# A change to a kernel

A Trainium2 kernel in raw Bass. Each change is traced through the code before it is run; then its result is given, and at the end why.

## The inputs

From the reference program:

~~~python
D_MODEL = 1024
BATCH = 1
SEQ = 1024
DEPTH = 1
D_MIX = D_MODEL
D_HGRN = D_MIX // 2
D_CONV = D_MIX - D_HGRN
HGRN_HEAD_DIM = 128
HGRN_HEADS = D_HGRN // HGRN_HEAD_DIM
CHUNK = 64
CONV_WIDTH = 31
CONV_PAD = CONV_WIDTH // 2
N_IN = 5 * D_HGRN + 2 * D_CONV
PEER_HEADS = 8
PEER_KEYS = 128
PEER_EXPERTS = PEER_KEYS * PEER_KEYS
PEER_TOPK = 16
PEER_DKEY = 256
PEER_HALF = PEER_DKEY // 2
PEER_BLOCK = 128
EPS = 1e-6
kernel_name = 'hgrn2_conformer_peer_hybrid_encoder'
_drawn_inputs = setup_inputs
def setup_inputs(seed: int = 0) -> dict:
    key = jax.random.key(seed)
    ks = jax.random.split(key, 24)
    nrm = jax.random.normal
    f32 = jnp.float32
    Dm = D_MODEL
    return {
        'x': nrm(ks[0], (BATCH, SEQ, Dm), f32),
        'c': nrm(ks[1], (BATCH, Dm), f32),
        'ada_w': nrm(ks[2], (DEPTH, Dm, 6 * Dm), f32) * (0.5 * Dm ** -0.5),
        'ada_b': nrm(ks[3], (DEPTH, 6 * Dm), f32) * 0.02,
        'norm_mix_g': 1.0 + 0.05 * nrm(ks[4], (DEPTH, Dm), f32),
        'w_in': nrm(ks[5], (DEPTH, Dm, N_IN), f32) * Dm ** -0.5,
        'lb_gamma_fwd': 0.1 * nrm(ks[6], (DEPTH + 1, D_HGRN), f32),
        'lb_gamma_bwd': 0.1 * nrm(ks[7], (DEPTH + 1, D_HGRN), f32),
        'hgrn_norm_g': 1.0 + 0.05 * nrm(ks[8], (DEPTH, D_HGRN), f32),
        'conv_w': nrm(ks[9], (DEPTH, CONV_WIDTH, D_CONV), f32) * CONV_WIDTH ** -0.5,
        'conv_b': 0.02 * nrm(ks[10], (DEPTH, D_CONV), f32),
        'conv_ln_g': 1.0 + 0.05 * nrm(ks[11], (DEPTH, D_CONV), f32),
        'conv_ln_b': 0.02 * nrm(ks[12], (DEPTH, D_CONV), f32),
        'w_out': nrm(ks[13], (DEPTH, D_MIX, Dm), f32) * D_MIX ** -0.5,
        'norm_ffn_g': 1.0 + 0.05 * nrm(ks[14], (DEPTH, Dm), f32),
        'peer_wq': nrm(ks[15], (DEPTH, Dm, PEER_HEADS * PEER_DKEY), f32) * Dm ** -0.5,
        'peer_keys1': nrm(ks[16], (DEPTH, PEER_KEYS, PEER_HALF), f32) * PEER_HALF ** -0.5,
        'peer_keys2': nrm(ks[17], (DEPTH, PEER_KEYS, PEER_HALF), f32) * PEER_HALF ** -0.5,
        'peer_u': nrm(ks[18], (DEPTH, PEER_EXPERTS, Dm), f32) * Dm ** -0.5,
        'peer_v': nrm(ks[19], (DEPTH, PEER_EXPERTS, Dm), f32),
        'final_ada_w': nrm(ks[20], (Dm, 2 * Dm), f32) * (0.5 * Dm ** -0.5),
        'final_ada_b': 0.02 * nrm(ks[21], (2 * Dm,), f32),
        'final_norm_g': 1.0 + 0.05 * nrm(ks[22], (Dm,), f32),
    }
def setup_inputs(seed=0):
    import zlib
    import numpy as np
    out = dict(_drawn_inputs(seed))
    spreads = {}
    factors = {'norm_mix_g': 2.798,
     'lb_gamma_fwd': 8.0,
     'lb_gamma_bwd': 8.0,
     'hgrn_norm_g': 3.813,
     'conv_b': 16.163,
     'conv_ln_g': 11.946,
     'conv_ln_b': 29.683,
     'norm_ffn_g': 3.073}
    for name, (base, spread) in spreads.items():
        noise = np.random.default_rng([zlib.crc32(name.encode()), seed]).standard_normal(out[name].shape)
        drawn = base * np.exp(spread * noise) if base else spread * noise
        out[name] = __import__('jax').numpy.asarray(drawn.astype(out[name].dtype))
    for name, factor in factors.items():
        out[name] = (out[name] * factor).astype(out[name].dtype)
    return out
~~~

## The kernel

This version passes the check below. Parts that the changes do not touch are left out, as marked.

~~~python
from contextlib import ExitStack
import numpy as np
import concourse.bass as bass
from concourse import mybir
F32 = mybir.dt.float32
BF16 = mybir.dt.bfloat16
F32R = mybir.dt.float32r
U32 = mybir.dt.uint32
I32 = mybir.dt.int32
ALU = mybir.AluOpType
ACT = mybir.ActivationFunctionType
AX = mybir.AxisListType
P = 128
T = 1024
D = 1024
DC = D // P
HALF = 512
HEADS = 4
CHUNK = 64
NCH = T // CHUNK
CONV_W = 31
PAD = CONV_W // 2
CONV_C = 4
# ... lines 24 to 33 left out
NB = T // P
# ... lines 35 to 44 left out
KB = 1024
BASE = 16512
R0 = BASE
F0 = BASE + 128 * KB
C0 = F0 + 72 * KB
# ... lines 50 to 54 left out
def constants(nc, m, io, sem):
    dma = sem("cols_in")
    with nc.Block() as block:
# ... lines 58 to 63 left out
        def _(pool):
            pool.memset(m.ones[:, :], 1.0)
            pool.memset(m.ident[:, :], 0.0)
# ... lines 67 to 70 left out
            pool.affine_select(out=m.ident[:, :], in_=m.ident[:, :], compare_op=ALU.not_equal, fill=1.0,
# ... lines 72 to 80 left out
            pool.tensor_copy(m.turn[:, :], m.ident[:, :])
            pool.drain()
def step1(nc, m, io, sem):
    at = m.at
    x = at("s1_x", [P, DC, T], F32, F0)
    ada = at("s1_ada", [P, 2, DC, D], F32, R0 + 64 * KB)
    acc = at("s1_acc", [P, 2, D], F32, F0 + 62 * KB)
    sq = at("s1_sq", [P, 2, T], F32, F0 + 32 * KB)
    r = at("s1_r", [P, T], F32, F0 + 48 * KB)
    raw = at("s1_raw", [P, 2, T], F32, F0 + 40 * KB)
    LO_POOL = 3
    lbt = at("s1_lbt", [P, 8, HEADS], F32, F0 + 61 * KB)
    col = m.col
    ctx = ExitStack()
    with ctx:
        ps_mod = ctx.enter_context(nc.psum_tensor("s1_mod", [P, 2 * DC], F32))
        ps_ss = ctx.enter_context(nc.psum_tensor("s1_ss", [P, T], F32))
# ... lines 98 to 105 left out
        def _(sp):
            for k in range(DC):
                sp.dma_start(x[:, k, :], io["xT"][k]).then_inc(x_in[k], 16)
            for n in range(4):
                v, ks = n // 2, slice(n % 2 * 4, n % 2 * 4 + 4)
# ... lines 111 to 115 left out
        def _(act):
# ... lines 117 to 127 left out
            for n in range(2):
                act.wait_ge(w_in[n], 16)
                act.activation(m.w_hi[n][:, :, :].rearrange("p k m -> p (k m)"), raw[:, n, :], ACT.Copy)\
                    .then_inc(w_rounded, 1)
            for k in range(DC):
                act.wait_ge(y_ready, k + 1)
                act.activation(m.hn_hi[:, k, :], x[:, k, :], ACT.Copy).then_inc(hi_ready, 1)
        @block.gpsimd
        def _(pool):
            pool.wait_ge(r_ready, 1)
            for k in range(DC):
                pool.tensor_tensor(x[:, k, :], x[:, k, :], r[:, :], ALU.mult).then_inc(xn_ready, 1)
# ... lines 140 to 147 left out
        def _(pe):
            for k in range(DC):
                pe.wait_ge(sq_ready, k + 1)
                for h in range(2):
                    mm = pe.matmul(ps_ss[:, h * HALF:(h + 1) * HALF], m.ones[:, :],
                                   sq[:, k % 2, h * HALF:(h + 1) * HALF], start=(k == 0), stop=(k == DC - 1))
                mm.then_inc(sq_used, 1)
# ... lines 155 to 163 left out
        def _(dve):
            def accumulate(v):
                for k in range(DC):
                    if k % 4 == 0:
                        dve.wait_ge(ada_in[2 * v + k // 4], 16)
                    if k == 0:
                        dve.tensor_scalar(acc[:, v, :], ada[:, v, k, :], m.cact[:, k:k + 1], None, ALU.mult)
                    else:
                        dve.scalar_tensor_tensor(acc[:, v, :], ada[:, v, k, :], m.cact[:, k:k + 1], acc[:, v, :],
                                                 ALU.mult, ALU.add)
# ... lines 174 to 186 left out
            dve.tensor_scalar(r[:, :], ps_ss[:, :], 1.0 / D, EPS, ALU.mult, ALU.add)
# ... lines 188 to 191 left out
            for d in range(2):
                dve.tensor_tensor(lbt[:, d, :], lbt[:, 4 + 2 * d, :], lbt[:, 5 + 2 * d, :], ALU.add)
# ... lines 194 to 196 left out
            for d in range(2):
                dve.tensor_tensor(m.lb[:, d, :], lbt[:, 4 + 2 * d, :], lbt[:, 2 + d, :], ALU.mult)
            dve.drain()
            dve.tensor_scalar(m.omlb[:, :, :], m.lb[:, :, :], -1.0, 1.0, ALU.mult, ALU.add)
            dve.wait_ge(mod_ready, 1)
            dve.tensor_tensor(m.mods[:, 0:2, :], ps_mod[:, :].rearrange("p (v k) -> p v k", v=2),
                              col("mod_b")[:, 0:2 * DC].rearrange("p (v k) -> p v k", v=2), ALU.add)
            dve.drain()
            dve.scalar_tensor_tensor(m.mods[:, 1, :], m.mods[:, 1, :], 1.0, col("g_mix"), ALU.add, ALU.mult)
# ... lines 206 to 209 left out
            for k in range(DC):
                dve.wait_ge(xn_ready, k + 1)
                dve.tensor_scalar(x[:, k, :], x[:, k, :], m.mods[:, 1, k:k + 1],
                                  m.mods[:, 0, k:k + 1], ALU.mult, ALU.add).then_inc(y_ready, 1)
                if 2 <= k < DC - LO_POOL + 2:
                    remainder(k - 2)
class Weights:
# ... lines 217 to 229 left out
    def round(self, act, pair, s):
        act.wait_ge(self.arrived[s], pair * 16 + 16)
        act.wait_ge(self.used, pair * 2 + s + 1)
        act.activation(self.hi[s][:, :, :], self.raw[s][:, :, :], ACT.Copy).then_inc(self.rounded, 1)
# ... lines 234 to 239 left out
def project(pe, out, w_hi, w_lo, x_hi, x_lo, ks=range(DC)):
    for k in ks:
        for h in range(2):
            c = slice(h * HALF, (h + 1) * HALF)
            pe.matmul(out[:, c], w_hi[:, k, :], x_hi[:, k, c], start=(k == 0), stop=False)
            pe.matmul(out[:, c], w_hi[:, k, :], x_lo[:, k, c], start=False, stop=False)
        for h in range(2):
            c = slice(h * HALF, (h + 1) * HALF)
            mm = pe.matmul(out[:, c], w_lo[:, k, :], x_hi[:, k, c], start=False, stop=(k == DC - 1))
    return mm
def head_inputs(m):
    h, W = Mem(), 4 * KB
    h.low = [m.at(f"head_low{d}", [P, T], F32, F0 + W * d) for d in range(2)]
    h.kk = [m.at(f"head_k{d}", [P, T], F32, F0 + W * (2 + d)) for d in range(2)]
    h.q, h.vT = (m.at(f"head_{n}", [P, T], F32, F0 + W * k) for n, k in (("q", 4), ("vT", 5)))
    return h
def step2(nc, m, io, sem):
    at, col = m.at, m.col
    A_SLOTS, A_PER = 3, 12
    head0 = m.head
    f = F0 + 28 * KB
# ... lines 261 to 267 left out
    e = R0 + 80 * KB
# ... lines 269 to 273 left out
    with ctx:
        w = Weights(m, sem, "s2w", f + 30 * KB)
        ps = [ctx.enter_context(nc.psum_tensor(f"s2_ps{s}", [P, T], F32)) for s in range(2)]
        ps_mu = ctx.enter_context(nc.psum_tensor("s2_mu", [P, T], F32))
        ps_var = ctx.enter_context(nc.psum_tensor("s2_var", [P, T], F32))
# ... lines 279 to 306 left out
        def _(act):
# ... lines 308 to 311 left out
            def scale_rows(c, items):
                for i in items:
                    if i == 0:
                        act.activation(ccol[:, :], m.cact[:, bass.ds(c * 2, 2)], ACT.Copy)
# ... lines 316 to 318 left out
                    act.activation(prod[:, i % 2, :], ada[:, i % A_SLOTS, :], ACT.Copy,
                                   scale=ccol[:, i // 6:i // 6 + 1])
                    act.drain().then_inc(prod_ready, 1)
                    act.sem_inc(ada_used, 1)
            def take(n):
                act.wait_ge(w.used, H0 + n + 3)
                src = ps[n % 2][:, :]
                if n < 2:
                    act.activation(head0.low[n][:, :], src, ACT.Sigmoid)
                    act.activation(head0.kk[n][:, :], src, ACT.Sigmoid, scale=-1.0)
                elif n == 2:
                    act.activation(head0.q[:, :], src, ACT.Silu)
                else:
                    act.activation(head0.vT[:, :], src, ACT.Copy)
# ... lines 333 to 359 left out
            for c in range(CONV_C):
                act.wait_ge(xr, c + 1)
                lg, lb = COL["ln_g"][0] + c, COL["ln_b"][0] + c
                act.activation(acc[:, c, :], acc[:, c, :], ACT.Silu, scale=m.cols[:, lg:lg + 1],
# ... lines 364 to 368 left out
        def _(pool):
# ... lines 370 to 373 left out
            def add_rows(c, items):
                for i in items:
# ... lines 376 to 378 left out
                    pool.tensor_tensor(vec[:, i % 6, :], vec[:, i % 6, :], prod[:, i % 2, :], ALU.add)\
# ... lines 380 to 390 left out
        def _(pe):
# ... lines 392 to 408 left out
            for c in range(CONV_C):
                pe.wait_ge(conv_done, c + 1)
                for h in range(2):
                    mm = pe.matmul(ps_mu[:, h * HALF:(h + 1) * HALF], m.ones[:, :],
                                   acc[:, c, h * HALF:(h + 1) * HALF], start=(c == 0), stop=(c == CONV_C - 1))
            mm.then_inc(mu_ready, 1)
            for c in range(CONV_C):
                pe.wait_ge(sq_ready, c + 1)
                for h in range(2):
                    mm = pe.matmul(ps_var[:, h * HALF:(h + 1) * HALF], m.ones[:, :],
                                   sq[c % 2][:, h * HALF:(h + 1) * HALF], start=(c == 0), stop=(c == CONV_C - 1))
                mm.then_inc(sq_used, 1)
            pe.drain().then_inc(var_ready, 1)
            pe.wait_ge(vec_ready, 1)
            for v in range(6):
                for c in range(DC):
                    mm = pe.matmul(ps_mu[:, v * DC + c:v * DC + c + 1], vec[:, v, c * P:(c + 1) * P], m.ones[:, 0:1],
# ... lines 426 to 428 left out
        def _(dve):
# ... lines 430 to 433 left out
            with dve.Fori(0, CONV_C) as c:
# ... lines 435 to 438 left out
                dve.tensor_tensor(hp[:, PAD:PAD + T], ps[1][:, :], sig[:, :], ALU.mult).then_inc(glu_done, 1)
                dve.drain()
                dve.tensor_scalar(work[:, :], hp[:, 0:T], tap[:, 0:1], tap[:, CONV_W:CONV_W + 1], ALU.mult, ALU.add)
                for k in range(1, CONV_W):
                    dve.drain()
                    dst = work[:, :] if k < CONV_W - 1 else acc[:, bass.ds(c, 1), :].rearrange("p a t -> p (a t)")
                    dve.scalar_tensor_tensor(dst, hp[:, k:k + T], tap[:, k:k + 1], work[:, :], ALU.mult, ALU.add)
                dve.drain().then_inc(conv_done, 1)
            dve.wait_ge(mu_ready, 1)
            for c in range(CONV_C):
                dve.scalar_tensor_tensor(acc[:, c, :], ps_mu[:, :], -1.0 / DCONV, acc[:, c, :], ALU.mult, ALU.add)
                dve.drain().then_inc(d_ready, 1)
            dve.wait_ge(var_ready, 1)
            dve.tensor_scalar(r[:, :], ps_var[:, :], 1.0 / DCONV, EPS, ALU.mult, ALU.add)
# ... lines 453 to 455 left out
            for c in range(CONV_C):
                dve.tensor_tensor(acc[:, c, :], acc[:, c, :], r[:, :], ALU.mult).then_inc(xr, 1)
            dve.wait_ge(mod_ready, 1)
            dve.tensor_tensor(m.mods[:, 2:8, :], ps_mu[:, 0:6 * DC].rearrange("p (v k) -> p v k", v=6),
                              col("mod_b")[:, 2 * DC:].rearrange("p (v k) -> p v k", v=6), ALU.add)
            dve.drain()
            for v, g in ((4, "g_ffn"), (7, "g_fin")):
                dve.scalar_tensor_tensor(m.mods[:, v, :], m.mods[:, v, :], 1.0, col(g), ALU.add, ALU.mult)
            dve.drain()
def step3(nc, m, io, sem):
    at = m.at
    W = 4 * KB
    f = [F0 + n * W for n in range(18)]
    low, kk, q, vT = m.head.low, m.head.kk, m.head.q, m.head.vT
    vtok = at("s3_vtok", [P, NB, P], F32, f[7])
# ... lines 471 to 475 left out
    e = R0 + 80 * KB
    state = [at(f"s3_state{d}", [P, NCH, P], F32, e + 8 * KB * d) for d in range(2)]
    st = [at(f"s3_st{d}", [P, NB, P], F32, e + 16 * KB + W * d) for d in range(2)]
    kt = [at(f"s3_kt{d}", [P, NB, P], F32, e + 24 * KB + W * d) for d in range(2)]
# ... lines 480 to 484 left out
    with ctx:
        w = Weights(m, sem, "s3w", e + 33 * KB)
        ps = [ctx.enter_context(nc.psum_tensor(f"s3_ps{s}", [P, T], F32)) for s in range(2)]
        po = ctx.enter_context(nc.psum_tensor("s3_po", [P, T], F32))
        pm = [ctx.enter_context(nc.psum_tensor(f"s3_pm{s}", [P, HALF], F32)) for s in range(2)]
# ... lines 490 to 506 left out
        def allowed(quad, d):
            t0 = quad // 2 * CHUNK + (quad % 2 * 32 if d == 0 else 0)
            t1 = quad // 2 * CHUNK + (CHUNK if d == 0 else quad % 2 * 32 + 32)
            return slice(32 * quad, 32 * quad + 32), t0, t1
# ... lines 511 to 514 left out
        FROM_DRAM = [HEADS + c for c in range(CONV_C)] + list(range(HEADS - 1))
        raw = [x[:, :, :].rearrange("p k m -> p (k m)") for x in w.raw]
        def tile_of(kind, h):
            return HEAD_TILES.index((kind, h)) - MADE
        @block.sync
        def _(sp):
# ... lines 521 to 525 left out
            for i, k in enumerate(FROM_DRAM):
# ... lines 527 to 534 left out
        def _(pool):
# ... lines 536 to 545 left out
            for i, k in enumerate(FROM_DRAM + [HEADS - 1]):
# ... lines 547 to 550 left out
        def _(pe):
            def project_part(kind, h, ks):
                n = tile_of(kind, h)
# ... lines 554 to 557 left out
                mm = project(pe, ps[n % 2], w.hi[n % 2], w.lo[n % 2], m.hn_hi, m.hn_lo, ks)
                if DC - 1 in ks:
                    mm.then_inc(w.used, 1)
            def project_tiles(h, *kinds):
                for kind in kinds:
                    project_part(kind, h, range(DC))
            def recurrence(h):
                count = [0, 0]
                def batch(i, make):
# ... lines 567 to 570 left out
                    for j in range(4):
                        mm = make(pm[b][:, j * P:(j + 1) * P], j)
                    mm.then_inc(pm_ready[b], 1)
# ... lines 574 to 577 left out
                for b in range(NB):
                    mm = pe.transpose(po[:, b * P:(b + 1) * P], vT[:, b * P:(b + 1) * P], m.ident[:, :])
                mm.then_inc(v_turned, 1)
                for d in range(2):
                    pe.wait_ge(ku_ready[d], h + 1)
                    for half in range(2):
                        batch(half, lambda out, j: pe.transpose(
                            out, ku[d][:, (4 * half + j) * P:(4 * half + j + 1) * P], m.ident[:, :]))
                for d in range(2):
                    pe.wait_ge(factors[d], h + 1)
                    for half in range(2):
                        def scores(out, j):
                            c = (4 * half + j) * P
                            for quad in range(4):
                                rows, t0, t1 = allowed(quad, d)
                                mm = pe.matmul(out[rows, t0:t1], kr[d][:, c + 32 * quad:c + 32 * quad + 32],
                                               qr[d][:, c + t0:c + t1], start=True, stop=True)
                            return mm
# ... lines 596 to 599 left out
                for part in range(4):
                    for odd in range(2):
                        def products(out, j):
                            d = j // 2
                            n, c = place(part, d, odd, j % 2)
                            rows = slice(odd * CHUNK, (odd + 1) * CHUNK)
# ... lines 606 to 610 left out
                for b in range(NB):
                    c = slice(b * P, (b + 1) * P)
                    pe.matmul(po[:, c], vtok[:, b, :], st[0][:, b, :], start=True, stop=False)
                    pe.matmul(po[:, c], vtok[:, b, :], st[1][:, b, :], start=False, stop=False)
                    for n in (2 * b, 2 * b + 1):
                        t = slice(n * CHUNK, (n + 1) * CHUNK)
                        pe.matmul(po[:, t], state[0][:, n, :], qe[0][:, t], start=False, stop=False)
                        mm = pe.matmul(po[:, t], state[1][:, NCH - 1 - n, :], qe[1][:, t], start=False, stop=(n % 2 == 1))
                mm.then_inc(o_ready, 1)
            def sums(h):
                pe.wait_ge(sq_ready, h + 1)
                for b in range(2):
                    pe.matmul(pm[b][:, :], m.ones[:, :], sq[:, b * HALF:(b + 1) * HALF],
# ... lines 624 to 637 left out
        def _(act):
# ... lines 639 to 641 left out
            def forget(h, d):
# ... lines 643 to 647 left out
                act.activation(kk[d][:, :], ps[n % 2][:, :], ACT.Sigmoid, scale=-1.0)
# ... lines 649 to 660 left out
            def value(h):
# ... lines 662 to 665 left out
                act.activation(vT[:, :], ps[n % 2][:, :], ACT.Copy)
# ... lines 667 to 678 left out
            def power(h, d):
# ... lines 680 to 682 left out
                act.activation(kr[d][:, :], qr[d][:, :], ACT.Exp, scale=-1.0)
# ... lines 684 to 692 left out
            def logs(h):
                for d in range(2):
                    act.activation(low[d][:, :], low[d][:, :], ACT.Ln, scale=m.omlb[:, d, h:h + 1],
# ... lines 696 to 702 left out
            for h in range(HEADS):
# ... lines 704 to 709 left out
                act.activation(vtok[:, :, :], po[:, :].rearrange("p (b v) -> p b v", b=NB), ACT.Copy)
# ... lines 711 to 713 left out
                for d in range(2):
                    for half in range(2):
                        act.wait_ge(pm_ready[half], 9 * h + d + 1)
                        act.activation(kt[d][:, 4 * half:4 * half + 4, :],
                                       pm[half][:, :].rearrange("p (b v) -> p b v", b=4), ACT.Copy)
# ... lines 719 to 727 left out
                if not nxt:
                    act.wait_ge(w.used, NT + 2)
                    for i, k in enumerate(FROM_DRAM):
                        act.wait_ge(w.arrived[i % 2], 16 * (NT // 2 + i // 2 + 2))
                        act.activation(m.hn_hi[:, k, :], raw[i % 2], ACT.Copy).then_inc(mix_hi, 1)
# ... lines 733 to 743 left out
            act.activation(m.hn_hi[:, HEADS - 1, :], o[:, :], ACT.Copy).then_inc(mix_hi, 1)
            act.wait_ge(stored, 16 * (HEADS - 1))
        @block.vector
        def _(dve):
            chunks = lambda ap: ap.rearrange("p (n c) -> p n c", c=CHUNK)
            def prepare(h):
                for d in range(2):
                    mid, last = (CHUNK // 2 - 1, CHUNK - 1) if d == 0 else (CHUNK // 2, 0)
                    dve.wait_ge(k_ready[d], h + 1)
                    dve.tensor_scalar(kk[d][:, :], kk[d][:, :], m.omlb[:, d, h:h + 1], None, ALU.mult)
# ... lines 754 to 758 left out
                    dve.tensor_tensor_scan(rev(qe[d][:, :], d), reset[:, :], rev(low[d][:, :], d), 0.0,
                                           ALU.mult, ALU.add)
# ... lines 761 to 766 left out
            def finish(h):
# ... lines 768 to 771 left out
                dve.tensor_tensor(o[:, :], o[:, :], r[:, :], ALU.mult)
                dve.drain()
                gain = COL["g_hgrn"][0] + h
                dve.scalar_tensor_tensor(o[:, :], o[:, :], m.cols[:, gain:gain + 1], g[:, :], ALU.mult, ALU.mult)
                dve.drain().then_inc(done, 1)
            prepare(0)
            for h in range(HEADS):
                dve.wait_ge(q_ready, h + 1)
                for d in range(2):
                    dve.wait_ge(ku_power[d], h + 1)
                    dve.tensor_tensor(ku[d][:, :], ku[d][:, :], kk[d][:, :], ALU.mult).then_inc(ku_ready[d], 1)
                    dve.wait_ge(powers[d], h + 1)
                    dve.tensor_tensor(kr[d][:, :], kr[d][:, :], kk[d][:, :], ALU.mult)
                    dve.tensor_tensor(qr[d][:, :], qr[d][:, :], q[:, :], ALU.mult)
                    dve.tensor_tensor(qe[d][:, :], qe[d][:, :], q[:, :], ALU.mult)
# ... lines 787 to 798 left out
                for part in range(4):
                    for odd in range(2):
                        dve.wait_ge(pm_ready[odd], 9 * h + 5 + part)
                    for j in range(4):
                        for d in range(2):
                            n = 4 * part + j
                            c = NCH - 1 - n if d else n
                            if n < NCH - 1:
                                slot = 2 * d + j // 2
                                dve.scalar_tensor_tensor(state[d][:, n + 1, :], state[d][:, n, :], dec[:, d, c:c + 1],
                                                         pm[c % 2][:, slot * P:(slot + 1) * P], ALU.mult, ALU.add)
# ... lines 810 to 819 left out
                for b in range(2):
                    dve.wait_ge(pm_ready[b], 9 * h + 9)
                    dve.tensor_scalar(r[:, b * HALF:(b + 1) * HALF], pm[b][:, :], 1.0 / P, EPS, ALU.mult, ALU.add)
                    dve.drain().then_inc(pm_used[b], 1)
            finish(HEADS - 1)
def step4(nc, m, io, sem):
    at = m.at
    h1 = at("s4_h1", [P, DC, T], F32, F0)
    x = at("s4_x", [P, 2, T], F32, F0 + 40 * KB)
    sq = at("s4_sq", [P, 2, T], F32, F0 + 56 * KB)
    r = at("s4_r", [P, T], F32, F0 + 64 * KB)
    ctx = ExitStack()
    with ctx:
        w = Weights(m, sem, "s4w", F0 + 48 * KB)
        ps = [ctx.enter_context(nc.psum_tensor(f"s4_ps{s}", [P, T], F32)) for s in range(2)]
        ps_ss = ctx.enter_context(nc.psum_tensor("s4_ss", [P, T], F32))
# ... lines 836 to 853 left out
        def _(act):
# ... lines 855 to 862 left out
            for k in range(DC):
                act.wait_ge(xn_ready, k + 1)
                act.activation(h1[:, k, :], h1[:, k, :], ACT.Identity, scale=m.mods[:, 4, k:k + 1],
                               bias=m.mods[:, 3, k:k + 1])
                act.drain()
                act.activation(m.hn_hi[:, k, :], h1[:, k, :], ACT.Copy).then_inc(y_hi, 1)
# ... lines 869 to 878 left out
        def _(pe):
            def sums(k):
                pe.wait_ge(sq_ready, k + 1)
                for h in range(2):
                    mm = pe.matmul(ps_ss[:, h * HALF:(h + 1) * HALF], m.ones[:, :],
                                   sq[:, k % 2, h * HALF:(h + 1) * HALF], start=(k == 0), stop=(k == DC - 1))
                mm.then_inc(sq_used, 1)
# ... lines 886 to 896 left out
        def _(dve):
            for k in range(DC):
                dve.wait_ge(w.used, k + 3)
                dve.wait_ge(x_in[k % 2], 16 * (k // 2 + 1))
                dve.scalar_tensor_tensor(h1[:, k, :], ps[k % 2][:, :], m.mods[:, 2, k:k + 1], x[:, k % 2, :],
                                         ALU.mult, ALU.add).then_inc(h1_ready, 1)
            dve.wait_ge(ss_ready, 1)
            dve.tensor_scalar(r[:, :], ps_ss[:, :], 1.0 / D, EPS, ALU.mult, ALU.add)
# ... lines 905 to 908 left out
            for k in range(DC):
                dve.tensor_tensor(h1[:, k, :], h1[:, k, :], r[:, :], ALU.mult).then_inc(xn_ready, 1)
# ... lines 911 to 913 left out
def step5(nc, m, io, sem):
    at = m.at
    q = [at(f"s5_q{s}", [P, T], F32, F0 + s * 4 * KB) for s in range(2)]
    sc = at("s5_sc", [P, 2, NB, KEYS], F32, F0 + 8 * KB)
    ctx = ExitStack()
    with ctx:
        w = Weights(m, sem, "s5w", F0 + 16 * KB)
        ps = [ctx.enter_context(nc.psum_tensor(f"s5_ps{s}", [P, T], F32)) for s in range(2)]
        pk = [ctx.enter_context(nc.psum_tensor(f"s5_pk{s}", [P, T], F32)) for s in range(2)]
# ... lines 923 to 935 left out
        def scores(pe, h, s):
            pe.wait_ge(q_ready, h * 2 + s + 3)
            pe.wait_ge(sc_taken, h * 2 + s + 1)
            for b in range(NB):
                mm = pe.matmul(pk[s][:, b * P:(b + 1) * P], q[s][:, b * P:(b + 1) * P], m.keysT[:, s, :],
                               start=True, stop=True)
            mm.then_inc(sc_made, 1)
# ... lines 943 to 955 left out
        def _(act):
            def query(h, s, again=True):
# ... lines 958 to 960 left out
                act.activation(q[s][:, :], ps[s][:, :], ACT.Copy).then_inc(q_ready, 1)
            def store(h, s):
                act.wait_ge(sc_taken, h * 2 + s + 3)
                act.dma_start(m.scores[:, :, bass.ds(h * 2 + s, 1), :].rearrange("b p c k -> p (b c) k"),
                              sc[:, s, :, :]).then_inc(stored[s], 16)
            query(0, 0, again=False)
            w.round(act, 1, 0)
            query(0, 1, again=False)
            w.round(act, 1, 1)
            store(0, 0)
            store(0, 1)
            with act.Fori(1, PH - 1) as h:
                query(h, 0)
                w.round(act, h + 1, 0)
                query(h, 1)
                w.round(act, h + 1, 1)
                store(h, 0)
                store(h, 1)
            for s in range(2):
                query(PH - 1, s)
            for s in range(2):
                store(PH - 1, s)
            for s in range(2):
                act.wait_ge(stored[s], 16 * PH)
        @block.vector
        def _(dve):
            dve.sem_inc(sc_taken, 2)
            for h in range(PH):
                for s in range(2):
                    dve.wait_ge(sc_made, h * 2 + s + 1)
                    if h:
                        dve.wait_ge(stored[s], h * 16)
                    dve.tensor_copy(sc[:, s, :, :], pk[s][:, :].rearrange("p (b k) -> p b k", b=NB))\
                       .then_inc(sc_taken, 1)
                dve.drain()
                for part in range(3):
                    m.picks.part(dve, h, part, sc[:, :, 0, :])
class Picks:
    def __init__(self, m, at):
        def buffer(name, shape, dt=F32):
            t = m.at(f"pk_{name}", shape, dt, self.end)
            self.end += -(-int(np.prod(shape[1:])) * 4 // 32) * 32
            return t
        self.end = at
        self.val = buffer("val", [P, 2 * PH, TOPK])
        self.key = buffer("key", [P, 2 * PH, TOPK], U32)
        self.rep = [buffer(f"rep{s}", [P, KEYS]) for s in range(2)]
        self.cand = buffer("cand", [P, TOPK, TOPK])
        self.cand2 = buffer("cand2", [P, TOPK, TOPK])
        self.best = buffer("best", [P, PH, TOPK])
        self.place = buffer("place", [P, PH, TOPK], U32)
    def part(self, dve, h, part, sc):
        (self.best8, self.next8, self.best_sums)[part](dve, h, sc)
    def best8(self, dve, h, sc):
        for n in (2 * h, 2 * h + 1):
            dve.max(out=self.val[:, n, 0:8], in_=sc[:, n % 2, :])
        dve.drain()
        for n in (2 * h, 2 * h + 1):
            dve.max_index(self.key[:, n, 0:8], self.val[:, n, 0:8], sc[:, n % 2, :])
            dve.match_replace(out=self.rep[n % 2][:, :], in_to_replace=self.val[:, n, 0:8], in_values=sc[:, n % 2, :],
                              imm_value=LOWEST)
        dve.drain()
    def next8(self, dve, h, sc):
        for n in (2 * h, 2 * h + 1):
            dve.max(out=self.val[:, n, 8:16], in_=self.rep[n % 2][:, :])
        dve.drain()
        for n in (2 * h, 2 * h + 1):
            dve.max_index(self.key[:, n, 8:16], self.val[:, n, 8:16], self.rep[n % 2][:, :])
        dve.tensor_tensor(self.cand[:, :, :], self.val[:, 2 * h, :].unsqueeze(2).broadcast_to([P, TOPK, TOPK]),
                          self.val[:, 2 * h + 1, :].unsqueeze(1).broadcast_to([P, TOPK, TOPK]), ALU.add)
        dve.drain()
    def best_sums(self, dve, h, sc):
        flat = [x[:, :, :].rearrange("p a b -> p (a b)") for x in (self.cand, self.cand2)]
        dve.max(out=self.best[:, h, 0:8], in_=flat[0])
        dve.drain()
        dve.max_index(self.place[:, h, 0:8], self.best[:, h, 0:8], flat[0])
        dve.match_replace(out=flat[1], in_to_replace=self.best[:, h, 0:8], in_values=flat[0], imm_value=LOWEST)
        dve.drain()
        dve.max(out=self.best[:, h, 8:16], in_=flat[1])
        dve.drain()
        dve.max_index(self.place[:, h, 8:16], self.best[:, h, 8:16], flat[1])
        dve.drain()
def step6(nc, m, io, sem):
# ... lines 1044 to 1049 stand in the diff
    eq = at("s6_eq", [P, P, TOPK], BF16, F0 + 56 * KB)
    ytok = at("s6_ytok", [P, D], F32, F0 + 60 * KB)
    end = m.picks.end
    def small(name, shape, dt=F32):
        nonlocal end
        t = at(f"s6_{name}", shape, dt, end)
        end += -(-int(np.prod(shape[1:])) * (2 if dt == BF16 else 4) // 32) * 32
        return t
    picks = m.picks
    key, best, place = picks.key, picks.best, picks.place
    keyf = small("keyf", [P, 2 * PH, TOPK], BF16)
    half = [small(f"half{s}", [P, P], U32) for s in range(2)]
    halff = [small(f"halff{s}", [P, P], BF16) for s in range(2)]
    count = small("count", [P, TOPK], BF16)
    found = small("found", [P, 2, P])
    norm = small("norm", [P, 2, PH])
    share = [small(f"share{s}", [P, P]) for s in range(3)]
# ... lines 1067 to 1080 stand in the diff
        h_made, gelu_done = sem("s6_h_made"), sem("s6_gelu_done")
        y_taken, y_turned, y_out = sem("s6_y_taken"), sem("s6_y_turned"), sem("s6_y_out")
        h1_in = sem("s6_h1_in")
        block = ctx.enter_context(nc.Block())
        def order():
            for j in range(P):
                yield "u", 0, j
            for b in range(NB - 1):
                for j in range(AHEAD):
                    yield "u", b + 1, j
                for j in range(P):
                    if j + AHEAD < P:
                        yield "u", b + 1, j + AHEAD
                    yield "v", b, j
# ... lines 1095 to 1100 stand in the diff
                sp.wait_ge(sc_used, b)
                sp.dma_start(sc[:, :, :], m.scores[b]).then_inc(sc_in, 16)
            sp.wait_ge(h_made, NB)
            sp.dma_start(m.h1_back[:, :, :], m.h1.rearrange("k p t -> p k t")).then_inc(h1_in, 16)
# ... lines 1105 to 1115 stand in the diff
        @block.tensor
        def _(pe):
# ... lines 1118 to 1124 stand in the diff
                    mm = pe.matmul(ph[b % 2][:, d], m.hn_lo[:, k, t], m.turn[:, :], start=False, stop=True)
                mm.then_inc(h_made, 1)
            def turn_y(b):
                pe.wait_ge(y_taken, b + 1)
                if b:
                    pe.wait_ge(y_out, b)
# ... lines 1131 to 1166 stand in the diff
            weights = lambda b: share[b % 3][:, :].rearrange("p (h j) -> p h j", h=PH)
# ... lines 1168 to 1175 stand in the diff
                dve.tensor_copy(keyf[:, :, :], key[:, :, :])
                dve.drain().then_inc(ex_in, 1)
                for s in range(2):
                    dve.tensor_copy(halff[s][:, :], half[s][:, :])
                dve.drain()
            def ranked_key(s, part):
                if part == 0:
                    dve.tensor_tensor(eq[:, :, :], halff[s][:, :].unsqueeze(2).broadcast_to([P, P, TOPK]),
                                      count[:, :].unsqueeze(1).broadcast_to([P, P, TOPK]), ALU.is_equal)
                elif part == 1:
                    ranked = keyf[:, :, :].rearrange("p (h s) a -> p h s a", s=2)[:, :, s, :].unsqueeze(2)
                    dve.tensor_tensor(eq4, eq4, ranked.broadcast_to([P, PH, TOPK, TOPK]), ALU.mult)
                else:
                    dve.tensor_reduce(found[:, s, :], eq[:, :, :], AX.X, ALU.add)
                dve.drain()
            def rows(b):
                dve.scalar_tensor_tensor(row[b % 3][:, :], found[:, 0, :], float(KEYS), found[:, 1, :],
                                         ALU.mult, ALU.add).then_inc(row_ready, 1)
            def normalise(b):
                dve.wait_ge(ex_out, b + 1)
                dve.tensor_reduce(norm[:, 0, :], weights(b), AX.X, ALU.add)
                dve.drain()
                dve.reciprocal(norm[:, 1, :], norm[:, 0, :])
                dve.drain()
                dve.tensor_tensor(weights(b), weights(b), norm[:, 1, :].unsqueeze(2).broadcast_to([P, PH, TOPK]), ALU.mult)
                dve.drain()
            def ranking(b, x):
                if x < 3 * PH:
                    if x == 0:
                        dve.wait_ge(sc_in, 16 * b)
                    picks.part(dve, x // 3, x % 3, sc[:, x // 3 * 2:x // 3 * 2 + 2, :])
                elif x == 24:
                    dve.drain().then_inc(sc_used, 1)
                    places(b)
                elif x < 31:
                    ranked_key((x - 25) // 3, (x - 25) % 3)
                else:
                    rows(b)
                    normalise(b)
            def take_u(b, j):
                n = number["u", b, j]
                dve.wait_ge(landed[n % SLOTS], 16 * (n // SLOTS + 1))
                if j == 0:
# ... lines 1219 to 1242 stand in the diff
                ranking(0, x)
            for j in range(P):
# ... lines 1245 to 1260 stand in the diff
    sq = at("s8_sq", [P, 2, T], F32, R0 + 32 * KB)
    r = at("s8_r", [P, T], F32, R0 + 40 * KB)
    ctx = ExitStack()
    with ctx:
        ps_ss = ctx.enter_context(nc.psum_tensor("s8_ss", [P, T], F32))
        h2_ready, sq_ready, sq_used, ss_ready, inv, root, xn_ready, done, stored = (
            sem(f"s8_{n}") for n in ("h2", "sqr", "squ", "ss", "inv", "root", "xn", "done", "st"))
        block = ctx.enter_context(nc.Block())
        @block.sync
        def _(sp):
            for k in range(DC):
                sp.wait_ge(done, k + 1)
                sp.dma_start(io["out"][k], y[:, k, :]).then_inc(stored, 16)
            sp.wait_ge(stored, 16 * DC)
        @block.scalar
        def _(act):
            for k in range(DC):
                act.wait_ge(h2_ready, k + 1)
                if k >= 2:
                    act.wait_ge(sq_used, k - 1)
                act.activation(sq[:, k % 2, :], y[:, k, :], ACT.Square).then_inc(sq_ready, 1)
            act.wait_ge(inv, 1)
            act.activation(r[:, :], r[:, :], ACT.Sqrt).then_inc(root, 1)
            for k in range(DC):
                act.wait_ge(xn_ready, k + 1)
                act.activation(y[:, k, :], y[:, k, :], ACT.Identity, scale=m.mods[:, 7, k:k + 1],
                               bias=m.mods[:, 6, k:k + 1]).then_inc(done, 1)
        @block.tensor
        def _(pe):
            for k in range(DC):
                pe.wait_ge(sq_ready, k + 1)
                for h in range(2):
                    mm = pe.matmul(ps_ss[:, h * HALF:(h + 1) * HALF], m.ones[:, :],
                                   sq[:, k % 2, h * HALF:(h + 1) * HALF], start=(k == 0), stop=(k == DC - 1))
                mm.then_inc(sq_used, 1)
            pe.drain().then_inc(ss_ready, 1)
        @block.vector
        def _(dve):
            for k in range(DC):
                dve.scalar_tensor_tensor(y[:, k, :], y[:, k, :], m.mods[:, 5, k:k + 1], h1[:, k, :], ALU.mult,
                                         ALU.add).then_inc(h2_ready, 1)
            dve.wait_ge(ss_ready, 1)
            dve.tensor_scalar(r[:, :], ps_ss[:, :], 1.0 / D, EPS, ALU.mult, ALU.add)
            dve.drain()
            dve.reciprocal(r[:, :], r[:, :]).then_inc(inv, 1)
            dve.wait_ge(root, 1)
            for k in range(DC):
                dve.tensor_tensor(y[:, k, :], y[:, k, :], r[:, :], ALU.mult).then_inc(xn_ready, 1)
STEPS = (step1, step2, step3, step4, step5, step6, step8)
def encoder_layer(nc, io, out, steps=7, scratch="Internal"):
    m = Mem()
    m.at = lambda name, shape, dt, off: nc.alloc_sbuf_tensor_at(name, shape, dt, offset=off)
    m.arena = nc.alloc_sbuf_tensor("arena", [P, (C0 + CB - BASE) // 4], F32)
    free = C0
    def constant(name, shape, dt=F32):
        nonlocal free
        t = m.at(name, shape, dt, free)
        free += -(-int(np.prod(shape[1:])) * 4 // 32) * 32
        assert free <= C0 + CB
        return t
    m.cols = constant("cols", [P, NCOL])
    m.ident = constant("ident", [P, P])
    m.ones = constant("ones", [P, P])
    m.iota = constant("iota", [P, KEYS])
    m.mask = constant("mask", [P, 2, P], I32)
    m.keysT = constant("keysT", [P, 2, KEYS])
    m.mods = constant("mods", [P, 8, DC])
    m.cact = constant("cact", [P, DC])
    m.turn = constant("turn", [P, P], F32R)
    m.lb = constant("lb", [P, 2, HEADS])
    m.omlb = constant("omlb", [P, 2, HEADS])
    m.hn_hi = m.at("hn_hi", [P, DC, T], F32R, R0)
    m.hn_lo = m.at("hn_lo", [P, DC, T], F32R, R0 + 32 * KB)
    m.w_hi = [m.at(f"w_hi{s}", [P, DC, P], F32R, R0 + 64 * KB + s * 8 * KB) for s in range(2)]
    m.w_lo = [m.at(f"w_lo{s}", [P, DC, P], F32R, R0 + 68 * KB + s * 8 * KB) for s in range(2)]
    m.head = head_inputs(m)
    m.picks = Picks(m, R0 + 112 * KB)
    m.h1_back = m.at("h1_back", [P, DC, T], F32, R0)
    m.y = m.at("y", [P, DC, T], F32, F0)
    m.col = lambda name: m.cols[:, COL[name][0]:COL[name][1]]
    dram = lambda name, shape: nc.dram_tensor(name, shape, F32, kind=scratch).ap()
    m.mix = dram("s_mix", [2 * HEADS, P, T])
    m.h1 = dram("s_h1", [DC, P, T])
    m.scores = dram("s_scores", [NB, P, 2 * PH, KEYS])
    for n, step in enumerate((constants,) + STEPS[:steps]):
        sems = []
        def sem(name):
            sems.append(nc.alloc_semaphore(name))
            return sems[-1]
# ... lines 1350 to 1352 left out
def kernel(**inputs):
# ... lines 1354 to 1357 left out
    io = {k: nc.dram_tensor(f"in_{k}", v.shape, mybir.dt.from_np(v.dtype), kind="ExternalInput").ap()
          for k, v in arrays.items()}
    out = nc.dram_tensor("out_T", (DC, P, T), F32, kind="ExternalOutput").ap()
# ... lines 1361 to 1364 left out
def layouts(inputs):
# ... lines 1366 to 1371 left out
    order = [x for c in range(CONV_C) for x in (cg + c, ca + c)]
    first = {"ff": ff, "fb": fb, "q": q, "v": i, "g": g}
    order += [first[kind] + h for kind, h in HEAD_TILES]
# ... lines 1375 to 1381 left out
    out = {
# ... lines 1383 to 1385 left out
        "w_in": w[order],
# ... lines 1387 to 1393 left out
~~~

## The check

Each version is built for the chip and then run in the instruction-level simulator with its race detector on. The run must end, and the outputs must be finite and agree with the reference within bounds. A version can fail by a data race, a semaphore race, a deadlock, NaN or inf, wrong values, a read of memory that it has not written, or a refusal by the build. The simulator fills memory that was never written with NaN and refuses most reads of bytes that still belong to an earlier tile.

## Change 1, to the kernel above

~~~diff
--- before.py
+++ after.py
@@ -1044,6 +1044,7 @@
     at = m.at
     SLOTS = 16
     AHEAD = 2
+    DIAGS = 4
     slot = ([at(f"s6_slot{s}", [P, D], F32, R0 + 64 * KB + 4 * KB * s) for s in range(12)]
             + [at(f"s6_slot{s}", [P, D], F32, F0 + 32 * KB + 4 * KB * (s - 12)) for s in range(12, SLOTS)])
     sc = at("s6_sc", [P, 2 * PH, KEYS], F32, F0 + 48 * KB)
@@ -1067,14 +1068,15 @@
     row = [small(f"row{s}", [P, P], U32) for s in range(3)]
     dot = [small(f"dot{s}", [P, P]) for s in range(2)]
     coef = [small(f"coef{s}", [P, P]) for s in range(2)]
-    assert end <= R0 + 128 * KB
+    diag = [small(f"diag{s}", [P, P]) for s in range(DIAGS)]
     ctx = ExitStack()
     with ctx:
         ph = [ctx.enter_context(nc.psum_tensor(f"s6_ph{s}", [P, D], F32)) for s in range(2)]
         py = ctx.enter_context(nc.psum_tensor("s6_py", [P, D], F32))
         pt = ctx.enter_context(nc.psum_tensor("s6_pt", [P, DC, P], F32))
         landed = [sem(f"s6_landed{s}") for s in range(SLOTS)]
-        slot_used = sem("s6_slot_used")
+        u_used, v_used = sem("s6_u_used"), sem("s6_v_used")
+        coef_ready, diag_ready = sem("s6_coef_ready"), sem("s6_diag_ready")
         row_ready, share_ready = sem("s6_row_ready"), sem("s6_share_ready")
         sc_in, sc_used = sem("s6_sc_in"), sem("s6_sc_used")
         ex_in, ex_out = sem("s6_ex_in"), sem("s6_ex_out")
@@ -1095,6 +1097,7 @@
             for j in range(P):
                 yield "v", NB - 1, j
         number = {what: n for n, what in enumerate(order())}
+        rank = lambda b, j: b * P + j
         @block.sync
         def _(sp):
             for b in range(1, NB):
@@ -1105,11 +1108,13 @@
             sp.wait_ge(h1_in, 16)
         @block.gpsimd
         def _(pool):
-            for n, (kind, b, j) in enumerate(order()):
+            wanted = list(order())
+            for n, (kind, b, j) in enumerate(wanted):
                 if j == 0:
                     pool.wait_ge(row_ready, b + 1)
                 if n >= SLOTS:
-                    pool.wait_ge(slot_used, n - SLOTS + 1)
+                    old_kind, old_b, old_j = wanted[n - SLOTS]
+                    pool.wait_ge(u_used if old_kind == "u" else v_used, rank(old_b, old_j) + 1)
                 pool.indirect_dma_start(out=slot[n % SLOTS][:, :], out_offset=None, in_=io[kind],
                                         in_offset=bass.IndirectOffsetOnAxis(ap=row[b % 3][:, j:j + 1], axis=0))\
                     .then_inc(landed[n % SLOTS], 16)
@@ -1118,7 +1123,7 @@
             def turn_h(b):
                 t = slice(b * P, (b + 1) * P)
                 if b >= 2:
-                    pe.wait_ge(slot_used, number["u", b - 2, P - 1] + 1)
+                    pe.wait_ge(u_used, rank(b - 2, P - 1) + 1)
                 for k in range(DC):
                     d = slice(k * P, (k + 1) * P)
                     pe.matmul(ph[b % 2][:, d], m.hn_hi[:, k, t], m.turn[:, :], start=True, stop=False)
@@ -1131,36 +1136,63 @@
                 for k in range(DC):
                     mm = pe.transpose(pt[:, k, :], ytok[:, k * P:(k + 1) * P], m.ident[:, :])
                 mm.then_inc(y_turned, 1)
+            def add_v(b, j):
+                n = number["v", b, j]
+                if j == 0 and b:
+                    pe.wait_ge(y_taken, b)
+                pe.wait_ge(landed[n % SLOTS], 16 * (n // SLOTS + 1))
+                pe.wait_ge(diag_ready, rank(b, j) + 1)
+                for h in range(2):
+                    c = slice(h * HALF, (h + 1) * HALF)
+                    mm = pe.matmul(py[:, c], diag[j % DIAGS][:, :], slot[n % SLOTS][:, c], start=(j == 0), stop=(j == P - 1))
+                mm.then_inc(v_used, 1)
             turn_h(0)
             turn_h(1)
             for b in range(NB):
-                if b + 2 < NB:
-                    turn_h(b + 2)
-                turn_y(b)
+                for j in range(P):
+                    add_v(b, j)
+                    if j == 8 and b:
+                        turn_y(b - 1)
+                    if j == 16 and b + 2 < NB:
+                        turn_h(b + 2)
+            turn_y(NB - 1)
         @block.scalar
         def _(act):
             def softmax(b):
                 act.wait_ge(ex_in, b + 1)
                 act.activation(share[b % 3][:, :], share[b % 3][:, :], ACT.Exp).then_inc(ex_out, 1)
             def gelu(b):
-                act.wait_ge(slot_used, number["u", b, P - 1] + 1)
+                act.wait_ge(u_used, rank(b, P - 1) + 1)
                 act.activation(dot[b % 2][:, :], dot[b % 2][:, :], ACT.Gelu).then_inc(gelu_done, 1)
+            def diagonal(b, j):
+                if j == 0:
+                    act.wait_ge(coef_ready, b + 1)
+                if rank(b, j) >= DIAGS:
+                    act.wait_ge(v_used, rank(b, j) - DIAGS + 1)
+                act.activation(diag[j % DIAGS][:, :], m.ident[:, :], ACT.Copy, scale=coef[b % 2][:, j:j + 1])\
+                    .then_inc(diag_ready, 1)
             def take_y(b):
-                act.wait_ge(slot_used, number["v", b, P - 1] + 1)
+                act.wait_ge(v_used, rank(b, P - 1) + 1)
                 if b:
                     act.wait_ge(y_turned, b)
                 act.activation(ytok[:, :], py[:, :], ACT.Copy).then_inc(y_taken, 1)
+            def place_y(b):
                 act.wait_ge(y_turned, b + 1)
                 act.activation(m.y[:, :, b * P:(b + 1) * P], pt[:, :, :], ACT.Copy).then_inc(y_out, 1)
             softmax(0)
             softmax(1)
             gelu(0)
             for b in range(NB):
-                if b + 2 < NB:
-                    softmax(b + 2)
+                for j in range(P):
+                    diagonal(b, j)
+                    if j == 16 and b:
+                        place_y(b - 1)
+                    if b + 2 < NB and j == 100:
+                        softmax(b + 2)
                 if b + 1 < NB:
                     gelu(b + 1)
                 take_y(b)
+            place_y(NB - 1)
             act.wait_ge(y_out, NB)
         @block.vector
         def _(dve):
@@ -1168,8 +1200,6 @@
             eq4 = eq[:, :, :].rearrange("p (h j) a -> p h j a", h=PH)
             def places(b):
                 flat = place[:, :, :].rearrange("p h j -> p (h j)")
-                if b >= 3:
-                    dve.wait_ge(slot_used, number["v", b - 3, P - 1] + 1)
                 dve.tensor_tensor(weights(b), best[:, :, :], best[:, :, 0:1].broadcast_to([P, PH, TOPK]), ALU.subtract)
                 dve.tensor_scalar(half[0][:, :], flat, 4, None, ALU.logical_shift_right)
                 dve.tensor_scalar(half[1][:, :], flat, 15, None, ALU.bitwise_and)
@@ -1219,24 +1249,12 @@
                     dve.wait_ge(h_made, b + 1)
                 s = slot[n % SLOTS][:, :]
                 dve.scalar_tensor_tensor(s, s, 1.0, ph[b % 2][:, :], ALU.mult, ALU.mult,
-                                         accum_out=dot[b % 2][:, j:j + 1]).then_inc(slot_used, 1)
-            def take_v(b, j):
-                n = number["v", b, j]
-                c = coef[b % 2]
-                if j == 0:
-                    dve.wait_ge(gelu_done, b + 1)
-                    dve.tensor_tensor(c[:, :], dot[b % 2][:, :], share[b % 3][:, :], ALU.mult)
-                    dve.drain()
-                    if b:
-                        dve.wait_ge(y_taken, b)
-                dve.wait_ge(landed[n % SLOTS], 16 * (n // SLOTS + 1))
-                s = slot[n % SLOTS][:, :]
-                if j == 0:
-                    dve.tensor_scalar(py[:, :], s, c[:, 0:1], None, ALU.mult).then_inc(slot_used, 1)
-                else:
-                    dve.wait_ge(slot_used, number["v", b, j - 1] + 1)
-                    dve.scalar_tensor_tensor(py[:, :], s, c[:, j:j + 1], py[:, :], ALU.mult, ALU.add)\
-                       .then_inc(slot_used, 1)
+                                         accum_out=dot[b % 2][:, j:j + 1]).then_inc(u_used, 1)
+            def coefficients(b):
+                dve.wait_ge(gelu_done, b + 1)
+                if b >= 2:
+                    dve.wait_ge(diag_ready, rank(b - 2, P - 1) + 1)
+                dve.tensor_tensor(coef[b % 2][:, :], dot[b % 2][:, :], share[b % 3][:, :], ALU.mult).then_inc(coef_ready, 1)
             dve.tensor_copy(count[:, :], m.iota[:, 0:TOPK])
             dve.drain()
             for x in range(24, 32):
@@ -1245,16 +1263,14 @@
                 take_u(0, j)
                 if j % 3 == 0 and j // 3 < 32:
                     ranking(1, j // 3)
-            for b in range(NB):
-                if b + 1 < NB:
-                    for j in range(AHEAD):
-                        take_u(b + 1, j)
+            for b in range(NB - 1):
                 for j in range(P):
-                    if b + 1 < NB and j + AHEAD < P:
-                        take_u(b + 1, j + AHEAD)
-                    take_v(b, j)
+                    take_u(b + 1, j)
+                    if j == AHEAD:
+                        coefficients(b)
                     if b + 2 < NB and j % 3 == 0 and j // 3 < 32:
                         ranking(b + 2, j // 3)
+            coefficients(NB - 1)
 def step8(nc, m, io, sem):
     at, y = m.at, m.y
     h1 = m.h1_back
~~~

### Trace

1. Hunks in order.
- `DIAGS = 4` is new.
- The line `assert end <= R0 + 128 * KB` goes. Four `small` buffers `diag0..3`, [P, P] F32, are added.
- `slot_used` becomes `u_used` and `v_used`. `coef_ready` and `diag_ready` are new, and so is `rank`.
- Pool: slot reuse waits on the counter of the old occupant's kind.
- PE: `turn_h` waits on `u_used`. `add_v` accumulates into `py` by matmul, and `turn_y` and `turn_h` move inside the j loop.
- ACT: `diagonal` and `place_y` are new. `softmax` and `gelu` move.
- DVE: the wait in `places` goes, `take_v` goes, `coefficients` is added, and the loop is reordered.

2. Slot reuse. Order n is u(0,0..127), then u(1,0), u(1,1), u(1,2), v(0,0), and so on. At n = 16 the old entry is u(0,0), so the wait is `u_used` >= 1. In the alternating stretch, where n - 16 lies in it too, it has the same kind, 8 positions back. `u_used` rises in DVE order and `v_used` in PE order, each in rank order, so `rank(old_b, old_j) + 1` names the right instruction. The skill states that matmuls complete in program order, so the increment on the second half covers both. Closed.

3. Does removing the wait in `places` expose `row[b % 3]` or `share[b % 3]`? `rows(b+2)` reuses row (b-1)%3, read by the v gathers of block b-1. It runs at j = 93 of loop b, after `take_u(b+1, 93)` waited for its landing. The pool issued that gather well over 16 entries after v(b-1,127), having waited `v_used` for v(b-1,127). So every reader of that row had finished. `share` is read by `coefficients(b-1)` on DVE itself, one loop earlier, with drains in between. Closed.

4. Does the ACT/DVE/PE cycle stall? In loop b, DVE blocks at j = 93 in `normalise(b+2)` for `softmax(b+2)`, which ACT reaches after `diagonal(b, 100)`. That diagonal needs `v_used` >= rank(b,100) - 3, that is, `add_v(b, 96)`. DVE has consumed u(b+1,93). The pool can issue until an entry's predecessor is u(b+1,94), which is u(b+1,102), so v(b,99) is already issued. 99 exceeds 96, so ACT gets there. `places(b+2)` at j = 72 precedes that. No stall.

5. Block boundary. `add_v(b,0)` waits `y_taken` >= b, from `take_y(b-1)`, which follows `gelu(b)`, which needs u(b,127), taken in DVE loop b-1. `coefficients(b)` after `take_u(b+1, 2)` needs `gelu_done` b+1. `turn_h(b+1)` ran at j = 16 of PE loop b-1, so `h_made` is there. `turn_y(b-1)` at j = 8 needs `y_out` b-1, from `place_y(b-2)` in ACT loop b-1. `place_y(b-1)` after `diagonal(b, 16)` needs `turn_y(b-1)`, which comes after `add_v(b, 8)`; that is reachable with four diagonals ahead. Closed.

6. `coef[b % 2]` is rewritten only after `diag_ready` >= rank(b-2,127)+1, and ACT reads it after `coef_ready` >= b+1. `diag[j % 4]` is rewritten only after `v_used` >= rank-3, which is the matmul four earlier. As named buffers these hold.

7. Legality and PSUM. `ph` takes 2 × 4 KiB, `py` 4 KiB and `pt` 4 KiB: 16 KiB, all eight banks. Each `add_v` matmul writes 512 columns, one bank. The two halves start at j = 0 in separate banks. The operands are F32 from SBUF and legal. `take_y` waits for the last `v_used`, and the next `py` write waits `y_taken`, so no two engines share the bank.

8. The new buffers with the assert gone: do they fit? `m.picks` starts at R0 + 112 KB, so 16384 bytes remain up to R0 + 128 KB, which is F0. `3 * PH` being 24 gives PH = 8; TOPK is 16 and KEYS is 128.
- Picks: val 1024, key 1024, rep 2 × 512, cand 1024, cand2 1024, best 512, place 512. Sum 6144.
- Small: keyf 512, half 1024, halff 512, count 32, found 1024, norm 64, share 1536, row 1536, dot 1024, coef 1024. Sum 8288.

So `end` was at 14432, under the old assert. Adding 4 × 512 = 2048 gives 16480, which is 96 bytes beyond 16384. `diag[3]` occupies offsets 15968 to 16480, so its columns 104 to 127 lie at F0 to F0 + 96.

9. Who else holds F0? `m.y = m.at("y", [P, DC, T], F32, F0)`. Those 96 bytes are `m.y[:, 0, 0:24]`, the first 24 tokens of block 0, written by `place_y(0)`: `act.activation(m.y[:, :, b * P:(b + 1) * P], pt[:, :, :], ACT.Copy)`. Fixed-offset aliasing is used throughout this kernel, so nothing printed makes the build refuse it.

10. Is the overlap ordered? In block 1 ACT runs `diagonal(1, 15)`, writing `diag[3]`, then `diagonal(1, 16)`, then `place_y(0)`. The strongest `v_used` wait before `place_y(0)` is that of `diagonal(1, 16)`: 144 - 4 + 1 = 141, so `add_v(1, 12)` is done. `y_turned` >= 1 only shows `add_v(1, 8)`. `add_v(1, 15)` reads all of `diag[3]` and raises `v_used` to 144. It waits for `diag_ready` 144, from `diagonal(1, 15)`, and nothing makes it run before or after `place_y(0)`. A PE read and an ACT write of the same SBUF bytes are therefore unordered: a data race.

11. Even with benign timing the values fail. `diagonal(1, 19)` next writes `diag[3]`, replacing `m.y[:, 0, 0:24]` with columns 104 to 127 of a scaled identity, mostly zeros. This repeats to the last block, and nothing rewrites block 0 of `m.y` before step8 reads `y[:, k, :]`.

12. Weighing. The semaphore counts, reuse waits and cycle checks all close. The fault is the 96-byte spill of `diag[3]` into `m.y`. The unordered pair is met in block 1 of step6, before the corrupted `y` reaches the output in step8. With the race detector on, the forecast is a data race between `place_y(0)` and `add_v(1, 15)`; wrong values would be the consequence if that went unreported.

Verdict before the run: it fails with a data race (chance of passing: 3 in 100).

### Result

The version read memory that it had not written, or went out of bounds.

~~~text
RuntimeError: Attempt to read data for sbuf tensor s6_diag3_5404 (id: 135) accessed memory that's potentially conflicting with
  - y_81 (line 1328, 
~~~

## Trying a fix

Steps 8 and 9 found this. The message, cut after its first entry, names s6_diag3 as the tensor read and y_81 as the conflicting one: the 96-byte spill over F0, where m.y begins. The buffers need 2048 bytes that no live step6 tensor shares.

~~~diff
--- before.py
+++ after.py
@@ -1069,5 +1069,6 @@
     dot = [small(f"dot{s}", [P, P]) for s in range(2)]
     coef = [small(f"coef{s}", [P, P]) for s in range(2)]
-    diag = [small(f"diag{s}", [P, P]) for s in range(DIAGS)]
+    assert end <= R0 + 128 * KB
+    diag = [at(f"s6_diag{s}", [P, P], F32, F0 + 64 * KB + 512 * s) for s in range(DIAGS)]
     ctx = ExitStack()
     with ctx:
~~~

The small buffers end at 14432 of 16384 bytes, so the restored assert holds. In step6, ytok ends at F0 + 64 KB and C0 starts at F0 + 72 KB; four diagonals fill only F0 + 64 to 66 KB. All four stay, so j % DIAGS still agrees with the reuse waits across blocks. The printed semaphore chains close. The remaining risk is a second fault in the accumulation that the early stop hid. Chance of passing: 90 in 100.

The patched version passed the check.

The run confirms that the spill was the fault that stopped the version, and no second fault shows. The patched version was not run on a chip. The patch cures the overlap: the diagonals get bytes that no live step6 tensor holds. It keeps all four diagonals and the whole change apart from the dropped assert, and gives up only 2048 free bytes. The assert does not bound the new place, but the printed sizes fit below `C0`.

## Why change 1 failed

The rule that decides comes from the stated check: the simulator refuses most reads of bytes that still belong to an earlier tile. Before the change, `assert end <= R0 + 128 * KB` protected these lines, since it would have stopped the build for any `small` buffer above it that ran past `F0`.

The code settles that a chip would be harmed (not run): `diagonal(1, 19)` and later ones overwrite 24 tokens of `m.y`, and step8 reads them.

The trace in hindsight. Steps 8 and 9 have the byte counts right on a recount. The misjudgement is in step 12: "With the race detector on, the forecast is a data race". It ranked only a race against wrong values and never set the overlap against the check's own sentence that the simulator refuses most reads of bytes that still belong to an earlier tile.

Step 10 shows `add_v(1, 15)` and `place_y(0)` are unordered, which is true, but a race was only one way of meeting that overlap. If `place_y(0)` writes first, the PE read of `diag[3]` meets `m.y`'s bytes. If it writes later, `diagonal(1, 19)` rewrites them, and step8's read of `y[:, k, :]` at k = 0 meets `diag[3]`'s bytes. Apart from a race reported earlier, a conflicting read therefore comes on either order, which the printed code and check show.

Step 11's wrong values need a run that gets past that refusal. The trace named no second, separate fault, and the patched version passed with only the placement changed and the assert restored. Step 1 has one harmless slip: the call `gelu(b + 1)` does not move in the diff; only the wait inside `gelu` changes.

To carry over. When a change adds buffers to a hand-placed region and drops the assert that bounded it, add up the bytes and find the tile that starts at the limit. If two tiles share bytes and each is written and then read, weigh the checker's refusal of a foreign tile's bytes beside a race.
